# Two adaptive-norm layers mixing SSD, GLA, HGRN and S5, with MLPs

A Trainium2 kernel in Tile, and a series of changes to it. Each change is traced through the code, then its result is given.

The kernel runs two layers on tokens held as 128-partition tiles: the first mixes an SSD scan with GLA, the second HGRN with S5, and each ends in an MLP. Most weights stream through the `wraw` slots and, except for `ada_w`, are split by `wsplit` into a high and a low F32R part, so that `mm3` builds each of their products from three matmuls in PSUM. Most of the modulation table `mod` comes from the generator `ada_steps`: eight turns of matmuls into one PSUM tile `ps`, one turn that copies it to `sb`, and one that transposes `sb` and adds the bias. Such generators (`ad`, `fill`, `s5`) are advanced by `step` between pieces of other work, so their turn counts decide which pools are open when each tile is taken. PSUM is shared as four `psd` and four `pss` slots of one bank each; the scheduler orders readers and writers of every tile and gives slots of a tag in code order.

## The inputs

The reference program's inputs, by name, type and shape:

~~~text
x: float32 [1, 256, 1024]
c: float32 [1, 1024]
ctx: float32 [1, 256, 1024]
c_ctx: float32 [1024]
ada_w: float32 [2, 1024, 6144]
ada_b: float32 [2, 6144]
norm1_w: float32 [2, 1024]
norm2_w: float32 [2, 1024]
ssd_gla_w_in: float32 [1, 1024, 6208]
ssd_conv_w: float32 [1, 3, 3, 2048]
ssd_conv_b: float32 [1, 2048]
ssd_dt_bias: float32 [1, 2, 16]
ssd_a_log: float32 [1, 2, 16]
ssd_d: float32 [1, 16]
ssd_norm_w: float32 [1, 1024]
gla_gate_w: float32 [1, 2, 16, 512]
gla_gate_b: float32 [1, 2, 512]
gla_norm_w: float32 [1, 128]
ssd_gla_w_out: float32 [1, 2048, 1024]
hgrn_s5_w_in: float32 [1, 1024, 5504]
hgrn_lb_logits: float32 [2, 2, 1024]
hgrn_norm_w: float32 [1, 128]
s5_a_re: float32 [1, 2, 24, 64]
s5_a_im: float32 [1, 2, 24, 64]
s5_log_dt: float32 [1, 2, 24]
s5_b_re: float32 [1, 24, 64, 16]
s5_b_im: float32 [1, 24, 64, 16]
s5_c_re: float32 [1, 24, 16, 64]
s5_c_im: float32 [1, 24, 16, 64]
s5_d: float32 [1, 384]
s5_glu_w: float32 [1, 384, 384]
s5_glu_b: float32 [1, 384]
hgrn_s5_w_out: float32 [1, 1408, 1024]
mlp_w1: float32 [2, 1024, 4096]
mlp_w2: float32 [2, 4096, 1024]
final_norm_w: float32 [1024]
~~~

## The kernel

This version passes the check below. Parts that the changes do not touch are left out, as marked.

~~~python
import math
from contextlib import ExitStack
import numpy as np
import concourse.bass as bass
import concourse.tile as tile
from concourse import mybir
F32 = mybir.dt.float32
F32R = mybir.dt.float32r
I32 = mybir.dt.int32
AF = mybir.ActivationFunctionType
ALU = mybir.AluOpType
MUL, ADD, SUB, MIN, MAX = ALU.mult, ALU.add, ALU.subtract, ALU.min, ALU.max
PSUM = bass.MemoryType.PSUM
P = 128
T = 512
DM = 1024
EPS = 1e-6
RAW, HL = 4, 4
PD, PQ = 4, 4
QB, HB = 3, 12
EB, UB = 2, 2
S5R = 3
CB = 4
NALT = 100
NID = 8
DTM = 11
NF = 2
ZN = 3, 1, 2, 2
ADN = 0, 6, 11, 0
WA = 0, 1
QP = -2, 1, 2, 5
VP = -2, -1, 0, -1
GP = -1, 0, 4, 6
SP = -2, -1, 1, 3, 3, 5
def emit(tc, A, out):
    nc = tc.nc
    V, S, G, PE, Q = nc.vector, nc.scalar, nc.gpsimd, nc.tensor, nc.sync
    top = ExitStack()
    def pool(name, bufs=1, side=None, stack=top, space=None):
        kw = dict(name=name, bufs=bufs, reuse_waits="tile")
        if side:
            kw["side"] = side
        if space is not None:
            kw["space"] = space
        return stack.enter_context(tc.tile_pool(**kw))
    cp = pool("const")
    hp = pool("acts")
    wp = pool("weights")
    pd = pool("psd", bufs=PD, space=PSUM)
    pq = pool("pss", bufs=PQ, space=PSUM)
    def tl(p, shape, tag, dt=F32, bufs=None):
        kw = dict(tag=tag, name=tag)
        if bufs is not None:
            kw["bufs"] = bufs
        return p.tile(list(shape), dt, **kw)
    def ps_d():
        return tl(pd, [P, T], "psd")
    def ps_s():
        return tl(pq, [P, T], "pss")
    reload, silus = [], []
    def behind(ins, other):
        tc.add_manual_dep(ins.ins, other.ins.name, mybir.DependencyInfo(
            mybir.DependencyClass.NoSync, mybir.DependencyReason.DATA), reason="one change of tables")
    def act(out_, in_, func, scale=1.0, bias=0.0):
        ins = S.activation(out=out_, in_=in_, func=func, scale=scale, bias=bias)
        if func is AF.Silu:
            silus.append(ins)
        elif reload and func in (AF.Exp, AF.Ln):
            behind(ins, reload[0])
    def tt(eng, o, a, b, op):
        eng.tensor_tensor(out=o, in0=a, in1=b, op=op)
    def ts(eng, o, a, s1, op0, s2=None, op1=None):
        if op1 is None:
            eng.tensor_scalar(out=o, in0=a, scalar1=s1, scalar2=None, op0=op0)
        else:
            eng.tensor_scalar(out=o, in0=a, scalar1=s1, scalar2=s2, op0=op0, op1=op1)
    def stt(eng, o, a, s, b, op0, op1):
        eng.scalar_tensor_tensor(out=o, in0=a, scalar=s, in1=b, op0=op0, op1=op1)
    def mm(o, l, r, start=True, stop=True):
        PE.matmul(o, lhsT=l, rhs=r, start=start, stop=stop, skip_group_check=True)
    def mm3(o, l, r, start, stop):
        mm(o, l[0], r[0], start, False)
        mm(o, l[0], r[1], False, False)
        mm(o, l[1], r[0], False, stop)
    def tr(o, i, rows=P):
        PE.transpose(o, i, ident[:rows, :rows])
    S.preload_act_table_set("natural_log_exp_and_others")
    ones = tl(cp, [P, P], "ones")
# ... lines 89 to 91 left out
    mb = tl(cp, [P, P], "mb")
    def asel(o, i, op, fill, base=0, cm=-1, pat=1):
        G.affine_select(out=o, in_=i, pattern=[[pat, P]], compare_op=op, fill=fill, base=base,
                        channel_multiplier=cm)
    asel(ident, ones, ALU.is_equal, 0.0)
# ... lines 97 to 103 left out
    def cumsum(o, x, d):
        n = x.shape[0]
        o, x = (t_ if d == 0 else t_[:, ::-1] for t_ in (o, x))
        V.tensor_tensor_scan(out=o, data0=rz[:n], data1=x, initial=0.0, op0=MUL, op1=ADD)
    def rows(ap, pat, **kw):
        return ap.rearrange(pat, **kw)
    vA = tl(cp, [P, P], "vA")
    vB = tl(cp, [P, 104], "vB")
    vC = tl(cp, [P, P], "vC")
    cs = tl(cp, [P, 8, 32], "cs")
    mod = [tl(cp, [P, 48, 2], f"mod{l}") for l in range(2)]
    dskip = tl(cp, [P, 16], "dskip")
    dtb = tl(cp, [64, 1], "dtb")
# ... lines 117 to 122 left out
    V.memset(nega, 0.0)
    def row(dst, ap):
        G.dma_start(out=dst, in_=ap)
    rcc = tl(sp, [16, P], "rowcc")
    vc = tl(sp, [P, 16], "vc")
# ... lines 128 to 143 left out
    row(rb[98:101], rows(A["s5_d"], "a (r p) -> (a r) p", p=P))
    row(rb[101:104], rows(A["s5_glu_b"], "a (r p) -> (a r) p", p=P))
    row(rc, conv_rows[0:P])
    for src, dst in (("ssd_dt_bias", dtb), ("ssd_a_log", nega)):
        for d in range(2):
            row(dst[32 * d:32 * d + 16], A[src][0, d].rearrange("(h o) -> h o", o=1))
    row(dskip, A["ssd_d"].broadcast_to([P, 16]))
    def small_t(src, dst, n):
        ps = ps_s()
        tr(ps[:, :n], src[:n], n)
        V.tensor_copy(dst[:, :n], ps[:, :n])
    def sigmoid_(buf):
        act(buf, buf, AF.Exp, scale=-1.0)
        act(buf, buf, AF.Ln, bias=1.0)
        act(buf, buf, AF.Exp, scale=-1.0)
    small_t(rcc, vc, 16)
    cg = tl(sp, [P, 16], "cg")
    ts(V, cg, vc, -44.0, MAX)
    sigmoid_(cg)
    V.memset(cs, 0.0)
    for s in range(2):
        tt(V, cs[:, :, s], vc[:, 8 * s:8 * s + 8], cg[:, 8 * s:8 * s + 8], MUL)
    def conv_w(tap, m):
        r = tap * 16 + m
        return vC[:, r:r + 1] if r < P else vB[:, 64 + r - P:65 + r - P]
    lo_eng = [V]
    lo_n = [0]
    def wtile(W, k0, kt, c0, n):
        raw = tl(wp, [P, kt, n], "wraw", bufs=RAW)
        Q.dma_start(out=raw, in_=W[k0 * P:(k0 + kt) * P, c0:c0 + n].rearrange("(k p) c -> p k c", p=P))
        return wsplit(raw, kt, n)
    def wsplit(raw, kt, n):
        hi = tl(wp, [P, kt, n], "whi", F32R, bufs=HL)
        lo = tl(wp, [P, kt, n], "wlo", F32R, bufs=HL)
        act(hi, raw, AF.Copy)
        eng = lo_eng[lo_n[0] % len(lo_eng)]
        lo_n[0] += 1
        tt(eng, lo, raw, hi, SUB)
        return hi, lo
    def ada_steps(l, g3, scratch):
        ps = ps_s()
        for k in range(8):
            for hf in range(2):
                raw = tl(wp, [P, 1024], "wraw", bufs=RAW)
                c0 = g3 * 2048 + 1024 * hf
                Q.dma_start(out=raw, in_=A["ada_w"][l, k * P:(k + 1) * P, c0:c0 + 1024])
                for g in range(2):
                    gg = 2 * hf + g
                    PE.matmul(ps[32 * gg:32 * gg + 32], lhsT=cs[:, k], rhs=raw[:, g * T:(g + 1) * T],
                              start=(k == 0), stop=(k == 7), skip_group_check=True,
                              tile_position=(0, 32 * gg))
            yield
        sb = scratch()
        act(sb, ps, AF.Copy)
        yield
        p2 = ps_s()
        for b in range(4):
            tr(p2[:, b * P:(b + 1) * P], sb[:, b * P:(b + 1) * P])
        src = p2.rearrange("p (b g r) -> p g b r", b=4, r=32)[:, :, :, 0:2]
        bias = vA[:, l * 48 + g3 * 16:l * 48 + g3 * 16 + 16].rearrange("p (g b) -> p g b", g=4)
        dst = mod[l][:, g3 * 16:g3 * 16 + 16].rearrange("p (g b) s -> p g b s", g=4)
        for s in range(2):
            tt(V, dst[:, :, :, s], src[:, :, :, s], bias, ADD)
        yield
    def ada_all(scratch, *lg):
        for l, g3 in lg:
            yield from ada_steps(l, g3, scratch)
    def step(it, n=1):
        for _ in range(n):
            next(it, None)
    def drain(it):
        for _ in it:
            pass
    def mod_scale(o, l, which, ks):
        j = 8 if which == 1 else 32
        w = vA[:, 96 + 16 * (which - 1) + 8 * l:104 + 16 * (which - 1) + 8 * l]
        for s in range(2):
            stt(V, o[:, ks, s], mod[l][:, j:j + 8, s][:, ks], 1.0, w[:, ks], ADD, MUL)
    HALF = {1: slice(0, 256), 0: slice(256, 512)}
    def norm(pl, src, l, which, t0=0):
        hi = tl(hp, [P, 8, T], "hhi", F32R)
        lo = tl(hp, [P, 8, T], "hlo", F32R)
        rstd, have = {}, set()
        scl = tl(cp, [P, 8, 2], f"ms{l}{which}")
        sh = mod[l][:, 0:8] if which == 1 else mod[l][:, 24:32]
        cut = lambda s: slice(HALF[s].start - t0, HALF[s].stop - t0)
        def stats(s, eng=None):
            ssq = ps_s()
            for k in range(8):
                sq = tl(pl, [P, 256], "nsa" if eng and k == 0 else "nsq", bufs=2)
                act(sq, src(k, cut(s)), AF.Square)
                if eng is None:
                    mm(ssq[:, :256], ones, sq, k == 0, k == 7)
                elif k == 0:
                    acc = sq
                else:
                    tt(eng, acc, acc, sq, ADD)
            if eng:
                mm(ssq[:, :256], ones, acc)
            r = rstd[s] = tl(pl, [P, 256], f"nrs{s}")
            act(r, ssq[:, :256], AF.Ln, scale=1.0 / DM, bias=eps)
            act(r, r, AF.Exp, scale=-0.5)
        def apply(s, ks=slice(0, 8)):
            if ks.start not in have:
                have.add(ks.start)
                mod_scale(scl, l, which, ks)
            a = cut(s)
            for k in range(ks.start, ks.stop):
                xh = tl(pl, [P, 256], "nxh", bufs=3)
                tt(V, xh, src(k, a), rstd[s], MUL)
                sc_, sh_ = scl[:, k, s:s + 1], sh[:, k, s:s + 1]
                act(hi[:, k, a], xh, AF.Identity, scale=sc_, bias=sh_)
                if k % NALT == 0:
                    act(xh, xh, AF.Identity, scale=sc_, bias=sh_)
                else:
                    ts(V, xh, xh, sc_, MUL, sh_, ADD)
                tt(V, lo[:, k, a], xh, hi[:, k, a], SUB)
        return (hi, lo), stats, apply
    def gemm_f(ps, w, xs, first=True, last=True):
        n_ = len(xs)
        for k, x in enumerate(xs):
            mm3(ps, (w[0][:, k], w[1][:, k]), x, first and k == 0, last and k == n_ - 1)
    def by_halves(jobs, mid=None):
        pss = [ps_d() for _ in jobs]
        for s in (1, 0):
            for ps, (w, xs, put) in zip(pss, jobs):
                gemm_f(ps[:, HALF[s]], w, xs(HALF[s]))
                put(s, ps)
            if s == 1 and mid:
                mid()
    def ktiles(x, a=slice(None)):
        return [(x[0][:, k, a], x[1][:, k, a]) for k in range(x[0].shape[1])]
    def gemm_t(W, c0, x, toks, put):
        w = [wtile(W, 4 * i, 4, c0, 256) for i in range(2)]
        for i, pair in enumerate(toks):
            ps = ps_d()
            for j, tok in enumerate(pair):
                t_ = slice(tok * P, (tok + 1) * P)
                for k in range(8):
                    wk = w[k // 4]
                    mm3(ps[:, 256 * j:256 * j + 256], (x[0][:, k, t_], x[1][:, k, t_]),
                        (wk[0][:, k % 4], wk[1][:, k % 4]), k == 0, k == 7)
            put(i, ps)
# ... lines 287 to 293 left out
    def s5_setup(stack, side, eng):
# ... lines 295 to 298 left out
        def sm(shape=(P, 24)):
            n_[0] += 1
            return tl(pl, list(shape), f"v{n_[0]}")
# ... lines 302 to 307 left out
        lr = sm((24, 2, 64))
        V.tensor_copy(lr, ld.to_broadcast([24, 2, 64]))
        bs = [sm((P, 12, 16)) for _ in range(2)]
        crow = [[sm((96, 2, 64)) for _ in range(2)] for _ in range(2)]
        for i, n_k in enumerate(("re", "im")):
            src = A["s5_b_" + n_k][0].rearrange("(a t) p c -> t p a c", t=2)
            for t2 in range(2):
                S.dma_start(out=bs[i][64 * t2:64 * t2 + 64], in_=src[t2])
            src = A["s5_c_" + n_k][0].rearrange("(a t) c p -> a c t p", t=2)
            for a in range(12):
                S.dma_start(out=crow[i][a // 6][16 * (a % 6):16 * (a % 6) + 16], in_=src[a])
        yield
        ps = ps_s()
# ... lines 321 to 325 left out
        MAGIC = 12582912.0
        def rnd(o, x, c):
            ts(V, o, x, c, MUL)
            ts(V, o, o, MAGIC, ADD)
            ts(V, o, o, -MAGIC, ADD)
        def split(c, bits, n):
            r, parts = c, []
            for _ in range(n - 1):
                e_ = math.floor(math.log2(abs(r))) - bits + 1
                q_ = math.floor(r / 2.0 ** e_) * 2.0 ** e_
                parts.append(q_)
                r -= q_
            return parts + [r]
        def minus_k(r, k, parts):
            for c in parts:
                stt(V, r, k, -c, r, MUL, ADD)
# ... lines 342 to 401 left out
        def cmul(orr, oi, ar, ai, br, bi, shape, nbi=None, eng=eng):
            n_e = int(np.prod(shape))
            names = " ".join(f"x{i}" for i in range(len(shape)))
            dims = {f"x{i}": v_ for i, v_ in enumerate(shape)}
            a_, b_ = (tl(plc, [P, 768], n)[:, :n_e].rearrange(f"p ({names}) -> p {names}", **dims) for n in ("cma", "cmb"))
            tt(eng, a_, ar, br, MUL)
            tt(eng, b_, ai, bi, MUL)
            tt(eng, orr, a_, b_, SUB)
            tt(eng, a_, ar, bi if nbi is None else nbi, MUL)
            tt(eng, b_, ai, br, MUL)
            tt(eng, oi, a_, b_, ADD if nbi is None else SUB)
        def pwr(i, j, n):
            cmul(pw[0][:, :, i + 1:i + 1 + n], pw[1][:, :, i + 1:i + 1 + n],
                 pw[0][:, :, 1:1 + n], pw[1][:, :, 1:1 + n],
                 pw[0][:, :, j:j + 1].to_broadcast([P, 24, n]), pw[1][:, :, j:j + 1].to_broadcast([P, 24, n]),
                 (24, n))
# ... lines 418 to 452 left out
        BB = [tl(pl, [P, 24, 16], f"BB{i}") for i in range(2)]
# ... lines 454 to 473 left out
        for d in range(2):
# ... lines 475 to 484 left out
            for a0 in range(0, 12, 4):
                sl = slice(a0, a0 + 4)
                Wt = [tl(pl, [P, 4, 8, 16], f"wt{i}") for i in range(2)]
                CL = [tl(pl, [P, 4, 9, 16], f"cl{i}") for i in range(2)]
# ... lines 489 to 519 left out
    def s5_run(pl, h, dst):
# ... lines 521 to 523 left out
        def put_u(f):
            def put(s, ps):
                a = HALF[s]
                if s == 0:
                    act(usb[:, f], ps[:, a], AF.Copy)
                V.tensor_copy(uj[:, f, :, a.start // 8:a.stop // 8], ps[:, a].rearrange("p (m j) -> p j m", j=8))
            return put
        by_halves([(wtile(W1i, 0, 8, 5120 + P * f, P), lambda a: ktiles(h, a), put_u(f)) for f in range(3)])
        ud = tc.dram_tile([384, 8, 64], F32, name="ud")
        U = tl(pl, [P, 24, 64], "U")
# ... lines 534 to 594 left out
        for t2 in range(2):
            TT = ring()
# ... lines 597 to 603 left out
        for d in range(2):
            for i in range(2):
                CL = ring()
# ... lines 607 to 718 left out
    def dt_proj():
        raw = tl(wp, [P, 8, P], "wraw", bufs=RAW)
        V.memset(raw, 0.0)
        for i, c0 in enumerate((3072, 3088, 5152, 5168)):
            Q.dma_start(out=raw[:, :, 32 * i:32 * i + 16], in_=W0[:, c0:c0 + 16].rearrange("(k p) c -> p k c", p=P))
        w = wsplit(raw, 8, P)
        ps = ps_d()
        gemm_f(ps, w, ktiles(h))
        act(dlr, ps, AF.Copy)
# ... lines 728 to 730 left out
    for m in order:
# ... lines 732 to 742 left out
        stt(V, acc[:, 0:255], src[:, 1:256], conv_w(5, m), acc[:, 0:255], MUL, ADD)
        si = src[:, 256:].rearrange("p (r c) -> p r c", c=64)
        ai = acc[:, 256:].rearrange("p (r c) -> p r c", c=64)
        for dr in (-1, 0, 1):
# ... lines 747 to 759 left out
        if m < 12:
            p2 = ps_s()
            for c in range(4):
                tr(p2[:, c * P:(c + 1) * P], fin[:, c * P:(c + 1) * P])
            dst = xtm[:, :, m * P:(m + 1) * P] if m < 8 else btm[:, :, (m - 8) * P:(m - 7) * P]
            act(dst, p2.rearrange("p (c f) -> p c f", c=4), AF.Copy)
    cv.close()
    x0.close()
    reload.append(S.preload_act_table_set("natural_log_exp_and_others"))
    for ins in silus:
        behind(reload[0], ins)
    tmp = ExitStack()
    tp = pool("dt", stack=tmp, side="right")
# ... lines 773 to 826 left out
    def bcol(t, c, lo_, n, w):
        return t[:, c, lo_:lo_ + n].unsqueeze(2).to_broadcast([P, n, w])
    def state(d, c, prev):
        xw = tl(s2, [P, DM], "xw", bufs=1)
        tt(V, xw.rearrange("p (h d) -> p h d", h=16), xtm[:, c].rearrange("p (h d) -> p h d", h=16),
           bcol(wts, c, 32 * d, 16, 64), MUL)
        o = tl(s2, [P, DM], f"H{d}", bufs=2)
        for hf in range(2):
            ps = ps_s()
            for g in range(2):
                gg = 2 * hf + g
                mm(ps[:, 256 * g:256 * g + 256], btm[:, c, gg * P:(gg + 1) * P], xw[:, gg * 256:gg * 256 + 256])
            oh = o[:, hf * T:(hf + 1) * T]
            if prev is None:
                act(oh, ps, AF.Copy)
            else:
                tt(V, oh.rearrange("p (h d) -> p h d", h=8),
                   prev[:, hf * T:(hf + 1) * T].rearrange("p (h d) -> p h d", h=8),
                   bcol(etot, c, 32 * d + 8 * hf, 8, 64), MUL)
                tt(V, oh, oh, ps, ADD)
        return o
    def scan_out(c, hs):
        S_ps = ps_s()
        for g in range(4):
            mm(S_ps[:, g * P:(g + 1) * P], bT[:, g, c * P:(c + 1) * P], cT[:, g, c * P:(c + 1) * P])
        Ssb = tl(s2, [P, 4, P], "Ssb", bufs=1)
        act(Ssb, S_ps.rearrange("p (g i) -> p g i", g=4), AF.Copy)
        sdt = tl(s2, [P, 4, P], "y", bufs=2)
        tt(V, sdt, Ssb, ident.unsqueeze(1).to_broadcast([P, 4, P]), MUL)
        sd = tl(s2, [P, 4, 1], "sd")
        V.tensor_reduce(out=sd, in_=sdt, axis=mybir.AxisListType.X, op=ADD)
        dsk = tl(s2, [P, 4, 4], "dsk")
        tt(V, dsk, dtm[:, c, 32:48].rearrange("p (g h) -> p g h", g=4), sd.to_broadcast([P, 4, 4]), MUL)
        dsk = dsk.rearrange("p g h -> p (g h)")
        tt(V, dsk, dsk, dskip, ADD)
        for hf in range(2):
            yI = ps_s()
            for g in (2 * hf, 2 * hf + 1):
                R = []
                for d in range(2):
                    R.append(tl(s2, [P, 4, P], f"R{d}", bufs=3))
                    S.dma_start(out=R[d], in_=acd[d, 4 * g:4 * g + 4, c * P:(c + 1) * P].partition_broadcast(P))
                X = R[0]
                for h_ in range(4):
                    act(R[1][:, h_], R[1][:, h_], AF.Identity, bias=lnd[:, c, 32 + 4 * g + h_:33 + 4 * g + h_])
                tt(V, X, X, bcol(lnd, c, 4 * g, 4, P), ADD)
                V.copy_predicated(X, ms.bitcast(I32).unsqueeze(1).to_broadcast([P, 4, P]), R[1])
                act(X, X, AF.Exp)
                tt(V, X, X, Ssb[:, g].unsqueeze(1).to_broadcast([P, 4, P]), MUL)
                for h_ in range(4):
                    hh = 4 * g + h_
                    o_ = (g % 2) * 256 + h_ * 64
                    for q_ in (0, 64):
                        PE.matmul(yI[q_:q_ + 64, o_:o_ + 64], lhsT=X[:, h_, q_:q_ + 64], rhs=xtm[:, c, hh * 64:hh * 64 + 64], start=True, stop=True, skip_group_check=True, tile_position=(0, q_))
                yield
            xs = xtm[:, c, hf * T:(hf + 1) * T]
            xs3 = xs.rearrange("p (h d) -> p h d", h=8)
            tt(V, xs3, xs3, dsk[:, 8 * hf:8 * hf + 8].unsqueeze(2).to_broadcast([P, 8, 64]), MUL)
            tt(V, xs, xs, yI, ADD)
            for d in range(2):
                if hs[d] is None:
                    continue
                yX = ps_s()
                for g in range(2):
                    gg = 2 * hf + g
                    mm(yX[:, 256 * g:256 * g + 256], cT[:, gg, c * P:(c + 1) * P], hs[d][:, gg * 256:gg * 256 + 256])
                t1 = tl(s2, [P, T], "y", bufs=2)
                tt(V, t1.rearrange("p (h d) -> p h d", h=8), yX.rearrange("p (h d) -> p h d", h=8),
                   bcol(eac, c, 32 * d + 8 * hf, 8, 64), MUL)
                tt(V, xs, xs, t1, ADD)
    def silu_ps(pl, ps, tag, bufs):
        sg = tl(pl, [P, T], tag, bufs=bufs)
        ts(V, sg, ps, -44.0, MAX)
        sigmoid_(sg)
        tt(V, sg, sg, ps, MUL)
        return sg
    PAIRS = ((0, 1), (2, 3))
    def two(t):
        return t.rearrange("p (t c) -> p t c", t=2)
    scr = [lambda: tl(s2, [P, T], "y", bufs=2)]
    adn = [0]
    def counted(it):
        for _ in it:
            adn[0] += 1
            yield
    ad = counted(ada_all(lambda: scr[0](), (0, 1), (0, 2)))
    def v_r_proj():
        for ch in range(4):
            def put(i, ps, ch=ch):
                act(vtm[:, 2 * i:2 * i + 2, 256 * ch:256 * ch + 256], two(ps), AF.Copy)
            gemm_t(W0, 4128 + 256 * ch, h, PAIRS, put)
            yield
        for ch in range(4):
            def put(i, ps, ch=ch):
                sg = sr[:, 2 * i:2 * i + 2, 256 * ch:256 * ch + 256]
                ts(V, sg, two(ps), -44.0, MAX)
                sigmoid_(sg)
                tt(V, sg, sg, two(ps), MUL)
            gemm_t(W0, 5184 + 256 * ch, h, PAIRS, put)
            yield
    fill = v_r_proj()
    f1 = state(0, 0, None)
    b1 = state(1, 1, None)
    step(fill)
    def run_out(c, hs):
        for i, _ in enumerate(scan_out(c, hs)):
            if i % 2 == 1:
                step(fill)
    f2 = state(0, 1, f1)
    b2 = state(1, 0, b1)
    run_out(0, (None, b1))
    run_out(1, (f1, None))
    f3 = state(0, 2, f2)
    b3 = state(1, 3, b2)
    run_out(2, (f2, b3))
    run_out(3, (f3, b2))
    vr = fill
    s2s.close()
    ssd.close()
    def both(gens):
        out_, live = [None, None], [0, 1]
        while live:
            for d in list(live):
                try:
                    next(gens[d])
                except StopIteration as e_:
                    out_[d] = e_.value
                    live.remove(d)
        return out_
    def lin_elem(pl, d, gc, q_, k_, kscal, esc, o0, nm):
        no = 4 - o0
        n = no * P
        cumsum(gc, gc, d)
        yield
        g3 = gc.rearrange("p (c t) -> p c t", t=P)
        last, mid = (P - 1, 63) if d == 0 else (0, 64)
        v3 = lambda t, m=no: t[:, :m * P].rearrange("p (c t) -> p c t", t=P)
        ke = tl(pl, [P, T], "ke", bufs=EB)
        ns = 3 if d == 0 else 4
        tt(V, v3(ke, ns), g3[:, :ns, last:last + 1].to_broadcast([P, ns, P]), g3[:, :ns], SUB)
        yield
        act(ke[:, :ns * P], ke[:, :ns * P], AF.Exp, scale=esc)
        gm = tl(pl, [P, n], "gm", bufs=EB)
        tt(V, v3(gm), g3[:, o0:], g3[:, o0:, mid:mid + 1].to_broadcast([P, no, P]), SUB)
        yield
        if kscal is None:
            tt(V, ke[:, :ns * P], ke[:, :ns * P], k_[:, :ns * P], MUL)
        else:
            stt(V, ke[:, :ns * P], k_[:, :ns * P], kscal, ke[:, :ns * P], MUL, MUL)
        qt = tl(pl, [P, n], nm + "qt", bufs=UB)
# ... lines 977 to 982 left out
        el, em = (tl(pl, [P, 4, 1], n_, bufs=2) for n_ in ("el", "em"))
        act(el, g3[:, :, last:last + 1], AF.Exp, scale=esc)
        act(em, g3[:, :, mid:mid + 1], AF.Exp, scale=esc)
        ps = ps_s()
        for i, c in enumerate((0, 1, 2) if d == 0 else (0, 1, 3)):
            tr(ps[:, i * P:(i + 1) * P], ke[:, c * P:(c + 1) * P])
        kd = tl(pl, [P, 384], nm + "kd", bufs=UB)
        act(kd, ps[:, :384], AF.Copy)
        yield
        kl = k_[:, o0 * P:]
        if kscal is None:
            tt(V, kt, kl, kt, MUL)
        else:
# ... lines 996 to 998 left out
    def lin_states(pl, d, kd, el, em, vsl, nh, o0, nm):
# ... lines 1000 to 1002 left out
        for i in range(3):
# ... lines 1004 to 1008 left out
            s_ = tl(pl, [P, P], "su", bufs=3)
            if prev is None:
                act(s_, ps, AF.Copy)
            else:
                stt(V, s_, prev, el[:, c], ps, MUL, ADD)
            prev = s_
            if nx >= o0:
                sts[nx] = tl(pl, [P, P], f"{nm}st{nx}", bufs=UB)
                act(sts[nx], s_, AF.Copy, scale=em[:, nx])
            yield
        return sts
    def att_pair(att, d, slots):
        for i, (r, kt, qt, c0) in enumerate(slots):
            o = i * P
            A_, B_ = slice(c0, c0 + 64), slice(c0 + 64, c0 + P)
            if d == 0:
                mm(att[0:64, o:o + P], kt[r, A_], qt[r, c0:c0 + P])
                mm(att[64:P, o + 64:o + P], kt[r, B_], qt[r, B_])
            else:
                mm(att[0:64, o:o + 64], kt[r, A_], qt[r, A_])
                mm(att[64:P, o:o + P], kt[r, B_], qt[r, c0:c0 + P])
    def masked(pm, d, att, n):
        a3 = att[:, :n * P].rearrange("p (s i) -> p s i", s=n)
        m = (mf if d == 0 else mb).bitcast(I32).unsqueeze(1)
        if d == 0:
            V.copy_predicated(pm[0:64], m[0:64].to_broadcast([64, n, P]), a3[0:64])
            V.copy_predicated(pm[64:P, :, 64:P], m[64:P, :, 64:P].to_broadcast([64, n, 64]), a3[64:P, :, 64:P])
        else:
            V.copy_predicated(pm[0:64, :, 0:64], m[0:64, :, 0:64].to_broadcast([64, n, 64]), a3[0:64, :, 0:64])
            V.copy_predicated(pm[64:P], m[64:P].to_broadcast([64, n, P]), a3[64:P])
    def new_masks(pl, n):
        pm = [tl(pl, [P, n, P], f"pm{d}") for d in range(2)]
        for d in range(2):
            G.memset(pm[d], 0.0)
        return pm
    def lin_out(pl, pm, units, o_dst):
        n = len(units)
        if n == 2:
            a_ = ps_s()
            att = [a_[:, d * 256:] for d in range(2)]
        else:
            att = [ps_s(), ps_s()]
        for d in range(2):
            att_pair(att[d], d, [u_[d] for u_ in units])
        for d in range(2):
            masked(pm[d], d, att[d], n)
        pa = tl(pl, [P, n, P], "pa", bufs=2)
        tt(V, pa, pm[0], pm[1], ADD)
        o = ps_s()
        for i, u_ in enumerate(units):
            os_ = o[:, i * P:(i + 1) * P]
            inter = [x_ for x_ in u_[3:] if x_ is not None]
            for j, (qd_, s_) in enumerate(inter):
                mm(os_, qd_, s_, j == 0, False)
            mm(os_, pa[:, i], u_[2], not inter, True)
        o_dst(o)
    def rstd_small(t_, n):
        act(t_, t_, AF.Ln, scale=1.0 / n, bias=eps)
        act(t_, t_, AF.Exp, scale=-0.5)
    gla = ExitStack()
# ... lines 1069 to 1074 left out
    ssq = tl(g1, [P, 4, 4], "ssqz")
    osq = tl(g1, [P, 4, 8], "osq")
    def z_proj():
        for g in range(4):
            def put(i, ps, g=g):
                sg = silu_ps(g2, ps, "sg", 1)
                ys = xtm[:, 2 * i:2 * i + 2, 256 * g:256 * g + 256]
                tt(V, ys, ys, two(sg), MUL)
                for j in range(2):
                    S.activation(out=sg[:, 256 * j:256 * j + 256], in_=ys[:, j], func=AF.Square,
                                 accum_out=ssq[:, 2 * i + j, g:g + 1])
            gemm_t(W0, 256 * g, h, PAIRS, put)
            yield
        rstd_small(ssq, 256)
        for c in range(4):
            y3 = xtm[:, c].rearrange("p (g f) -> p g f", g=4)
            tt(V, y3, y3, ssq[:, c].unsqueeze(2).to_broadcast([P, 4, 256]), MUL)
        yield
    def vr_z():
        yield from vr
        yield from z_proj()
    fill = vr_z()
    def gla_w(t_):
        return [wtile(W0, 0, 8, c0 + P * t_, P) for c0 in (3104, 3616)]
    def gla_in(t_, ws):
        qk = []
        for w, sc in zip(ws, (0.125, 1.0)):
            ps = ps_d()
            gemm_f(ps, w, ktiles(h))
            d_ = tl(g2, [P, T], "gq" if sc != 1.0 else "gk", bufs=QB)
            act(d_, ps, AF.Copy, scale=sc)
            qk.append(d_)
        def chain(d):
            ps = ps_s()
            b0 = 64 + 32 * d
            mm(ps, gw[b0:b0 + 16, t_ * P:(t_ + 1) * P], dlr[b0:b0 + 16])
            gb = vB[:, 24 + 4 * d + t_:25 + 4 * d + t_]
            e1 = tl(g2, [P, T], "ge1", bufs=2)
            act(e1, ps, AF.Abs, bias=gb)
            yield
            act(e1, e1, AF.Exp, scale=-1.0)
            yield
            act(e1, e1, AF.Ln, bias=1.0)
            lg = tl(g2, [P, T], "gc", bufs=2)
            ts(V, lg, ps, gb, ADD, 0.0, MIN)
            yield
            tt(V, lg, lg, e1, SUB)
            yield
            nm = f"g{d}"
            qt, kt, kd, el, em = yield from lin_elem(g2, d, lg, qk[0], qk[1], None, 1.0 / 16.0, 0, nm)
            sts = yield from lin_states(g2, d, kd, el, em, lambda c, hh: vtm[:, c, (2 * t_ + hh) * P:(2 * t_ + hh + 1) * P],
                                        2, 0, nm)
            return qt, kt, sts
        return both([chain(d) for d in range(2)])
    def gla_out(t_, el_):
        for hh in range(2):
            units = []
            r = slice(64 * hh, 64 * hh + 64)
            hd_ = 2 * t_ + hh
            hs_ = slice(hd_ * P, (hd_ + 1) * P)
            for c in range(4):
                cs_ = slice(c * P, (c + 1) * P)
                un = [(r, el_[0][1], el_[0][0], c * P), (r, el_[1][1], el_[1][0], c * P), vtm[:, c, hs_]]
                for d in range(2):
                    s_ = el_[d][2].get(c)
                    un.append(None if s_ is None else (el_[d][0][r, cs_], s_[r]))
                units.append(un)
            def put(o, hs_=hs_, hd_=hd_):
                o3 = o.rearrange("p (c f) -> p c f", c=4)
                ov = vtm[:, :, hs_]
                sq = tl(g2, [P, 4, P], "pa", bufs=2)
                for c in range(4):
                    S.activation(out=sq[:, c], in_=o3[:, c], func=AF.Square, accum_out=osq[:, c, hd_:hd_ + 1])
                tt(V, ov, o3, sr[:, :, hs_], MUL)
                rstd_small(osq[:, :, hd_:hd_ + 1], 128)
                tt(V, ov, ov, osq[:, :, hd_:hd_ + 1].to_broadcast([P, 4, P]), MUL)
            lin_out(g2, pmask, units, put)
    scr[0] = lambda: tl(g2, [P, T], "ge1", bufs=2)
    cur = gla_in(0, gla_w(0))
    wn = gla_w(1)
    for t_ in range(4):
        step(fill, ZN[t_])
        nxt = gla_in(t_ + 1, wn) if t_ < 3 else None
        wn = gla_w(t_ + 2) if t_ < 2 else None
        step(ad, ADN[t_])
        if t_ == 3:
            drain(fill)
            step(ad, max(0, 10 - adn[0]))
        gla_out(t_, cur)
        cur = nxt
    gla.close()
    lo_eng[:] = [V]
    WO = A["ssd_gla_w_out"][0]
    mgs = ExitStack()
    mg = pool("mixg", stack=mgs, side="right")
    scr[0] = lambda: tl(mg, [P, T], "adasb")
    for part, src in enumerate((xtm, vtm)):
        if part == 0:
            mx = [tl(hp, [P, 8, T], n, F32R) for n in ("hhi", "hlo")]
        else:
            mx = [tl(mg, [P, 8, T], n, F32R) for n in ("mgh", "mgl")]
        for f in range(8):
            ps = ps_s()
            for c in range(4):
                tr(ps[:, c * P:(c + 1) * P], src[:, c, f * P:(f + 1) * P])
            nw = vB[:, 16 + f:17 + f] if part == 0 else vB[:, 96:97]
            act(mx[0][:, f], ps, AF.Copy, scale=nw)
            stt(V, mx[1][:, f], ps, nw, mx[0][:, f], MUL, SUB)
        if part == 0:
            xT = tl(xp, [P, 8, T], "xtm")
            S.dma_start(out=xT, in_=xd.rearrange("k p t -> p k t"))
        def add_out(m):
            def put(s, ps):
                a = HALF[s]
                stt(V, xT[:, m, a], ps[:, a], mod[0][:, 16 + m, s:s + 1], xT[:, m, a], MUL, ADD)
            return put
        nf = 8 if part == 0 else 4
        for m in range(nf):
            step(ad, WA[part])
            w = wtile(WO, 8 * part, 8, m * P, P)
            ps = ps_d()
            gemm_f(ps, w, ktiles(mx))
            for s in (1, 0):
                add_out(m)(s, ps)
    drain(ad)
    np_ = ExitStack()
    n1 = pool("norm", stack=np_)
# ... lines 1202 to 1209 left out
    def relu2(pl, ps, n, sq_eng):
        r = tl(pl, [P, T], "mr", bufs=2)[:, :n]
        act(r, ps, AF.Relu)
        tt(sq_eng, r, r, r, MUL)
        hi, lo = (tl(pl, [P, n], t, F32R, bufs=HB) for t in ("hidh", "hidl"))
        act(hi, r, AF.Copy)
        tt(V, lo, r, hi, SUB)
        return hi, lo
    def mlp(pl, l, h, x, extra, mid):
        W1, W2 = A["mlp_w1"][l], A["mlp_w2"][l]
        hid = {}
        def up(k):
            w = wtile(W1, 0, 8, k * P, P)
            ps = ps_d()
            gemm_f(ps, w, ktiles(h))
            hid[k] = relu2(pl, ps, T, V)
            step(extra)
        def add_out(m):
            def put(s, ps):
                a = HALF[s]
                stt(V, x[:, m, a], ps[:, a], mod[l][:, 40 + m, s:s + 1], x[:, m, a], MUL, ADD)
            return put
        def keep(k):
            def put(s, ps):
                if s == 0:
                    hid[k] = relu2(pl, ps, T, V)
            return put
# ... lines 1237 to 1239 left out
        for q in range(4):
# ... lines 1241 to 1243 left out
            for m in range(4 if q == 3 else 8):
# ... lines 1245 to 1247 left out
                for s in (1, 0):
                    add_out(m)(s, ps)
                step(extra)
            for k in range(8 * q + 12, min(8 * q + 16, 32)):
                up(k)
# ... lines 1253 to 1258 left out
    def background():
        ad = ada_all(lambda: tl(mp, [P, T], "mr", bufs=2), (1, 0), (1, 1), (1, 2))
        for i in range(30):
            step(s5i)
            yield
            step(ad)
            yield
        for _ in s5i:
            yield
        s5s.close()
    np_ = ExitStack()
    def next_norm():
        n1 = pool("norm", stack=np_)
        r = norm(n1, lambda k, a: xT[:, k, a], 1, 1)
        nn.extend(r)
        r[1](1, G)
        r[2](1)
# ... lines 1276 to 1292 left out
    s5 = s5_run(pool("s5run", stack=sx, side="right"), h, ym)
    lo_eng[:] = [V]
    step(s5)
    hg = ExitStack()
    h1 = pool("hgrn", stack=hg)
# ... lines 1298 to 1310 left out
    ts(V, omlb, lb, -1.0, MUL, 1.0, ADD)
    osq = tl(h1, [P, 2, 8], "osq1")
    def q_proj(ch):
        ps = ps_d()
        for mi in range(2):
            w = wtile(W1i, 0, 8, 256 * ch + P * mi, P)
            gemm_f(ps[:, 256 * mi:256 * mi + 256], w, ktiles(hl))
        q_ = qs[:, 2 * ch:2 * ch + 2]
        ts(V, q_, two(ps), -44.0, MAX)
        sigmoid_(q_)
        tt(V, q_, q_, two(ps), MUL)
    def v_proj(ch):
        def put(i, ps):
            act(vtm[:, 2 * i:2 * i + 2, 256 * ch:256 * ch + 256], two(ps), AF.Copy)
        gemm_t(W1i, 1024 + 256 * ch, h, PAIRS, put)
    def g_proj(ch):
        def put(i, ps):
            g_ = sgl[:, :, 256 * ch:256 * ch + 256]
            ts(V, g_, two(ps), -44.0, MAX)
            sigmoid_(g_)
            tt(V, g_, g_, two(ps), MUL)
        gemm_t(W1i, 4096 + 256 * ch, h, ((2, 3),), put)
    def hgrn_in(hd_):
        def chain(d):
            r = 8 * d + hd_
            w = wtile(W1i, 0, 8, 2048 + P * r, P)
            ps = ps_d()
            gemm_f(ps, w, ktiles(h))
            E = tl(h2, [P, T], "hE", bufs=2)
# ... lines 1340 to 1342 left out
            L = tl(h2, [P, T], "hL", bufs=2)
# ... lines 1344 to 1356 left out
        return both([chain(d) for d in range(2)])
    def hgrn_out(hd_, res):
        units = []
        hs_ = slice(hd_ * P, (hd_ + 1) * P)
# ... lines 1361 to 1366 left out
        def put(o):
            sq = tl(h2, [P, 2, P], "pa", bufs=2)
            for c in range(2):
                S.activation(out=sq[:, c], in_=o[:, c * P:(c + 1) * P], func=AF.Square,
                             accum_out=osq[:, c, hd_:hd_ + 1])
            rstd_small(osq[:, :, hd_:hd_ + 1], 128)
            for c in range(2):
                stt(V, vtm[:, 2 + c, hs_], o[:, c * P:(c + 1) * P], osq[:, c, hd_:hd_ + 1], sgl[:, c, hs_], MUL, MUL)
        lin_out(h2, pmask, units, put)
    def projs(slot):
        for f_, at in ((q_proj, QP), (v_proj, VP), (g_proj, GP)):
            for ch in range(4):
                if at[ch] == slot:
                    f_(ch)
        for a_ in SP:
            if a_ == slot:
                step(s5)
# ... lines 1384 to 1388 left out
    def y_out(b):
        w = wtile(WO, 8, 3, 256 * b, 256)
        for i in range(2):
            gemm_f(po[b][:, HALF[1 - i]], [w_[:, :, i * P:(i + 1) * P] for w_ in w], ktiles(ym), i == 0, False)
    cur = hgrn_in(0)
    WO = A["hgrn_s5_w_out"][0]
# ... lines 1395 to 1411 left out
    def head_out(f):
        ps = ps_s()
        for c in range(2):
            tr(ps[:, c * P:(c + 1) * P], vtm[:, 2 + c, f * P:(f + 1) * P])
        act(mx[0][:, f], ps[:, :256], AF.Copy, scale=vB[:, 97:98])
        stt(V, mx[1][:, f], ps[:, :256], vB[:, 97:98], mx[0][:, f], MUL, SUB)
# ... lines 1418 to 1490 left out
_INS = ['x', 'c', 'ctx', 'c_ctx', 'ada_w', 'ada_b', 'norm1_w', 'norm2_w', 'ssd_gla_w_in', 'ssd_conv_w', 'ssd_conv_b',
# ... lines 1492 to 1494 left out
def kernel(**inputs):
# ... lines 1496 to 1499 left out
    for name in _INS:
        a = np.ascontiguousarray(inputs[name])
        arrays[f"in_{name}_dram"] = a
        A[name] = nc.dram_tensor(f"in_{name}_dram", a.shape, mybir.dt.from_np(a.dtype), kind="ExternalInput").ap()
    out = nc.dram_tensor("out_0_dram", (1, 256, DM), F32, kind="ExternalOutput").ap()
# ... lines 1505 to 1509 left out
~~~

## The check

Each version is built for the chip and then run in the instruction-level simulator with its race detector on. The run must end, and the outputs must be finite and agree with the reference within bounds. A version can fail by a data race (a PSUM bank conflict among them), a semaphore race, a deadlock, NaN or inf, wrong values, a read of memory that it has not written, or a refusal by the build. The simulator fills memory that was never written with NaN and refuses most reads of bytes that still belong to an earlier tile. Tile gives a tile its slot at its first write; tiles of one tag take their slots in the order in which the code first writes them, while other ready work may be reordered; a deadlock over slots is found when the kernel is built.

## Change 1, to the kernel above

~~~diff
--- before.py
+++ after.py
@@ -26,7 +26,7 @@
 DTM = 11
 NF = 2
 ZN = 3, 1, 2, 2
-ADN = 0, 6, 11, 0
+ADN = 2, 5, 5, 0
 WA = 0, 1
 QP = -2, 1, 2, 5
 VP = -2, -1, 0, -1
@@ -187,11 +187,10 @@
                 raw = tl(wp, [P, 1024], "wraw", bufs=RAW)
                 c0 = g3 * 2048 + 1024 * hf
                 Q.dma_start(out=raw, in_=A["ada_w"][l, k * P:(k + 1) * P, c0:c0 + 1024])
-                for g in range(2):
-                    gg = 2 * hf + g
-                    PE.matmul(ps[32 * gg:32 * gg + 32], lhsT=cs[:, k], rhs=raw[:, g * T:(g + 1) * T],
-                              start=(k == 0), stop=(k == 7), skip_group_check=True,
-                              tile_position=(0, 32 * gg))
+                for g in range(4):
+                    PE.matmul(ps[32 * g:32 * g + 32, 256 * hf:256 * hf + 256], lhsT=cs[:, k],
+                              rhs=raw[:, 256 * g:256 * g + 256], start=(k + hf == 0), stop=(k + hf == 8),
+                              skip_group_check=True, tile_position=(0, 32 * g))
             yield
         sb = scratch()
         act(sb, ps, AF.Copy)
@@ -199,11 +198,12 @@
         p2 = ps_s()
         for b in range(4):
             tr(p2[:, b * P:(b + 1) * P], sb[:, b * P:(b + 1) * P])
-        src = p2.rearrange("p (b g r) -> p g b r", b=4, r=32)[:, :, :, 0:2]
-        bias = vA[:, l * 48 + g3 * 16:l * 48 + g3 * 16 + 16].rearrange("p (g b) -> p g b", g=4)
-        dst = mod[l][:, g3 * 16:g3 * 16 + 16].rearrange("p (g b) s -> p g b s", g=4)
-        for s in range(2):
-            tt(V, dst[:, :, :, s], src[:, :, :, s], bias, ADD)
+        for hf in range(2):
+            o_ = g3 * 16 + 8 * hf
+            src = p2[:, 256 * hf:256 * hf + 256].rearrange("p (b g r) -> p g b r", b=2, r=32)[:, :, :, 0:2]
+            bias = vA[:, l * 48 + o_:l * 48 + o_ + 8].rearrange("p (g b) -> p g b", g=4)
+            dst = mod[l][:, o_:o_ + 8].rearrange("p (g b) s -> p g b s", g=4)
+            tt(V, dst, src, bias.unsqueeze(3).to_broadcast([P, 4, 2, 2]), ADD)
         yield
     def ada_all(scratch, *lg):
         for l, g3 in lg:
~~~

ada_steps now spreads each raw over four 256-column matmuls into one half of ps with a single start per quadrant, mod is read back in that layout, and ADN becomes 2, 5, 5, 0. Two things are to be checked: whether the hf = 1 columns, whose first matmul lacks start, begin from cleared written-bits, and whether src, bias and dst index the same 128-column block of mod.

`start=(k + hf == 0)` is true once per quadrant, for the hf = 0 matmul of k = 0. It writes 256 columns, but a start clears the written-bits of the whole 2 KiB bank on its 32 partitions, and `ps`, 512 fp32 columns wide, is exactly that bank. The hf = 1 matmul of the same g writes the same tile, so the scheduler keeps it second, and matmuls complete in order. It finds columns 256 to 511 clear and overwrites them; k = 1 to 7 then add in both halves.

Column 256 * hf + 128 * b + p of quadrant g holds block 8 * hf + 2 * g + b. The transposes put its row s at `p2` column 256 * hf + 128 * b + 32 * g + s, which is what `src` names as (g, b, s). `bias` and `dst` start at `o_`, which is g3 * 16 + 8 * hf, and index 2 * g + b: the same block.

With ADN the count of `ad` goes 2, 7, 12. Turns 9 and 10, which write and read the first `sb`, fall in one call while ge1 is open; the second `sb` is taken from adasb.

Verdict: it passes the check.

Result: the version passed the check.

## Change 2, on top of change 1

~~~diff
--- before.py
+++ after.py
@@ -26,7 +26,7 @@
 DTM = 11
 NF = 2
 ZN = 3, 1, 2, 2
-ADN = 2, 5, 5, 0
+ADN = 2, 5, 4, 0
 WA = 0, 1
 QP = -2, 1, 2, 5
 VP = -2, -1, 0, -1
@@ -189,7 +189,7 @@
                 Q.dma_start(out=raw, in_=A["ada_w"][l, k * P:(k + 1) * P, c0:c0 + 1024])
                 for g in range(4):
                     PE.matmul(ps[32 * g:32 * g + 32, 256 * hf:256 * hf + 256], lhsT=cs[:, k],
-                              rhs=raw[:, 256 * g:256 * g + 256], start=(k + hf == 0), stop=(k + hf == 8),
+                              rhs=raw[:, 256 * g:256 * g + 256], start=(k == 0), stop=(k == 7),
                               skip_group_check=True, tile_position=(0, 32 * g))
             yield
         sb = scratch()
~~~

The ada_steps matmuls now take start=(k == 0) and stop=(k == 7) in both column halves of ps, and the third entry of ADN falls from 5 to 4. Two things are to be checked: whether the k = 0 product of each half is still in the sum when its k = 1 matmul lands, and whether no sb in ge1 still awaits its transposes when gla.close() runs.

For quadrant g at k = 0, hf = 0 writes columns 0 to 255 of `ps` with start. Next hf = 1 writes columns 256 to 511 of the same bank and the same 32 partitions, again with start. The Trainium skill, "PSUM — Partial Sum Buffer", states that a start clears the bits over the whole 2 KiB bank on the quadrants written, not only over its own columns. The data of columns 0 to 255 stays, but their bits are now clear.

At k = 1 the hf = 0 matmul carries no start, finds clear bits and overwrites. The k = 0 product of that half is gone, and its sum holds seven of eight terms; the hf = 1 half keeps all eight. Every group of 16 blocks that `ada_steps` fills in `mod` thus has blocks 0 to 7 wrong.

The count of `ad` goes 2, 7, 11. Turns 8 to 11 are one call at t_ = 2, so `sb` is written at turn 9 and transposed at turn 10, both before `gla.close()`; the next `sb` comes from adasb. The build has no obstacle there, and the short sums reach both norms of layer 1, as shift (columns 0 to 7) or scale (32 to 39), and the gates in columns 16 to 23.

Verdict: it gives wrong values.

Result: the version gave wrong values.

~~~text
output 0 (1, 256, 1024): relative error 1.535e-01 (under 2e-2 is asked for); farthest at (0, 57, 141): 1.508615255355835 for 0.15227200090885162
~~~

## Change 3, to the kernel above

~~~diff
--- before.py
+++ after.py
@@ -187,11 +187,10 @@
                 raw = tl(wp, [P, 1024], "wraw", bufs=RAW)
                 c0 = g3 * 2048 + 1024 * hf
                 Q.dma_start(out=raw, in_=A["ada_w"][l, k * P:(k + 1) * P, c0:c0 + 1024])
-                for g in range(2):
-                    gg = 2 * hf + g
-                    PE.matmul(ps[32 * gg:32 * gg + 32], lhsT=cs[:, k], rhs=raw[:, g * T:(g + 1) * T],
-                              start=(k == 0), stop=(k == 7), skip_group_check=True,
-                              tile_position=(0, 32 * gg))
+                for g in range(4):
+                    PE.matmul(ps[32 * g:32 * g + 32, 256 * hf:256 * hf + 256], lhsT=cs[:, k],
+                              rhs=raw[:, 256 * g:256 * g + 256], start=(k + hf == 0), stop=(k + hf == 8),
+                              skip_group_check=True, tile_position=(0, 32 * g))
             yield
         sb = scratch()
         act(sb, ps, AF.Copy)
~~~

ada_steps now spreads each raw over four 256-column matmuls, one per quadrant of ps, with hf choosing the column half and start given only at k + hf == 0. Two things are to be checked: whether the src, bias and dst views that fill mod match the placement of column blocks in ps, and whether the hf = 1 columns start from cleared written-bits.

The matmul of (hf, g) takes columns 256 * g to 256 * g + 255 of a raw that starts at column 1024 * hf of the group, and writes them to quadrant g at column 256 * hf. In 128-column blocks, quadrant g at column block b, with b from 0 to 3, holds block 8 * (b // 2) + 2 * g + b % 2. The read-back is untouched: `src` takes `p2` as (b g r) with b=4, and `bias` and `dst` are split as (g b) with g=4, which is index 4 * g + b.

The two agree only for g = 0 with b = 0, 1 and g = 3 with b = 2, 3. For g = 0, b = 2 block 8 lands in column 2 of the group. So 12 of the 16 columns get another block's product, added to their own bias. With g3 = 0 this mixes shifts and scales.

At the second place the start of k = 0, hf = 0 clears the whole bank on quadrant g, and the hf = 1 matmul follows it into the same tile and overwrites. All eight k accumulate there; the sums are right but stored under wrong indices, so `norm` and the output gates use modulation of other channels.

Verdict: it gives wrong values.

Result: the version gave wrong values.

~~~text
output 0 (1, 256, 1024): relative error 5.903e-01 (under 2e-2 is asked for); farthest at (0, 116, 871): -3.4944567680358887 for 1.4233521223068237
~~~

## Change 4, on top of change 1

~~~diff
--- before.py
+++ after.py
@@ -930,8 +930,7 @@
     step(fill)
     def run_out(c, hs):
         for i, _ in enumerate(scan_out(c, hs)):
-            if i % 2 == 1:
-                step(fill)
+            step(fill if i % 2 == 1 else ad)
     f2 = state(0, 1, f1)
     b2 = state(1, 0, b1)
     run_out(0, (None, b1))
~~~

run_out now steps ad on the even turns of scan_out, where it formerly did nothing, and still steps fill on the odd ones. Two things are to be checked: whether the pss slots suffice while the ps of ada_steps stays live across scan_out and gla_in, and whether each sb comes from a pool that stays open until its transposes have read it.

`scan_out` yields four times, so each of the four `run_out` calls steps `ad` twice: eight turns, all k of the first `ps`. That `ps` stays live until turn 9, after gla_in(1) in the code. Beside it, `scan_out` has one `pss` tile at a time, since `S_ps` is copied before `yI` begins and `yI` is added before `yX`. In `gla_in` each of two chains has one, read before its next. `lin_out` has two `att`, read by `masked` before `o` is first written. The most live at once is 1 + 2 = 3 of PQ = 4, and one bank per tile keeps the open group's bits undisturbed.

The scratch is chosen when `scr[0]()` is called, at turns 9 and 19. ADN gives 2 at t_ = 0, which is turns 9 and 10; 5 at t_ = 1, turns 11 to 15; 5 at t_ = 2, turns 16 to 20. By turn 9 `scr[0]` names ge1 in g2. Each `sb` is written and transposed within one `step` call, and all 20 turns end before `gla.close()`. Later steps of `ad` do nothing.

Verdict: it passes the check.

Result: the version passed the check.

## Change 5, to the kernel above

~~~diff
--- before.py
+++ after.py
@@ -1142,14 +1142,16 @@
             def put(o, hs_=hs_, hd_=hd_):
                 o3 = o.rearrange("p (c f) -> p c f", c=4)
                 ov = vtm[:, :, hs_]
+                act(ov, o3, AF.Copy)
                 sq = tl(g2, [P, 4, P], "pa", bufs=2)
-                for c in range(4):
-                    S.activation(out=sq[:, c], in_=o3[:, c], func=AF.Square, accum_out=osq[:, c, hd_:hd_ + 1])
-                tt(V, ov, o3, sr[:, :, hs_], MUL)
+                tt(G, sq, ov, ov, MUL)
+                tt(G, ov, ov, sr[:, :, hs_], MUL)
+                V.tensor_reduce(out=osq[:, :, hd_:hd_ + 1], in_=sq, axis=mybir.AxisListType.X, op=ADD)
                 rstd_small(osq[:, :, hd_:hd_ + 1], 128)
                 tt(V, ov, ov, osq[:, :, hd_:hd_ + 1].to_broadcast([P, 4, P]), MUL)
             lin_out(g2, pmask, units, put)
     scr[0] = lambda: tl(g2, [P, T], "ge1", bufs=2)
+    lo_eng[:] = [V, V, G]
     cur = gla_in(0, gla_w(0))
     wn = gla_w(1)
     for t_ in range(4):
~~~

The put of gla_out now copies o3 into ov, squares and gates on G, and sums squares with V.tensor_reduce, while lo_eng gives G every third wsplit subtraction during the GLA part. Two things are to be checked: whether sq is formed from ov after the copy and before the product with sr replaces it, and whether every operand handed to G lies in SBUF.

`act(ov, o3, AF.Copy)` writes `ov` on S. `tt(G, sq, ov, ov, MUL)` reads it, `tt(G, ov, ov, sr[:, :, hs_], MUL)` reads and overwrites it, and `V.tensor_reduce` reads `sq`. All name tiles, so the scheduler orders the copy before the square, and the square's read before the gated write. `sq` therefore holds squares of the plain output. The reduction over the last axis of [P, 4, P] fills the same four `osq` columns, each a sum of 128 squares, which `rstd_small` scales by 1/128. The last product multiplies the gated `ov` by that factor.

The Trainium skill, "PSUM — Partial Sum Buffer", says that GpSimd cannot touch PSUM and that PSUM has eight banks of 2 KiB. `pd` and `pq` take four each. `o3` is the PSUM view, and only S reads it here. `vtm` is a matmul operand and `sr` spans four chunks of 1024 columns, too large for any `psd` or `pss` tile, so both lie in SBUF, as does `sq` from g2. In `wsplit`, `raw`, `hi` and `lo` all come from `wp`, an SBUF pool. Every operand of G is reachable.

Verdict: it passes the check.

Result: the version passed the check.

## Change 6, to the kernel above

~~~diff
--- before.py
+++ after.py
@@ -26,7 +26,7 @@
 DTM = 11
 NF = 2
 ZN = 3, 1, 2, 2
-ADN = 0, 6, 11, 0
+ADN = 2, 5, 5, 0
 WA = 0, 1
 QP = -2, 1, 2, 5
 VP = -2, -1, 0, -1
@@ -930,8 +930,7 @@
     step(fill)
     def run_out(c, hs):
         for i, _ in enumerate(scan_out(c, hs)):
-            if i % 2 == 1:
-                step(fill)
+            step(fill if i % 2 == 1 else ad)
     f2 = state(0, 1, f1)
     b2 = state(1, 0, b1)
     run_out(0, (None, b1))
~~~

run_out now steps ad on the even turns of scan_out as well as fill on the odd ones, and ADN becomes 2, 5, 5, 0. Two things are to be checked: whether each sb of ada_steps is written and read while the pool that scr[0] names is open, and whether the pss slots suffice while an unfinished ps is held through scan_out and gla_in.

One `ada_steps` takes ten turns: eight of k, turn 9 with `sb = scratch()` and its copy, turn 10 with the transposes. `scan_out` yields four times, so four `run_out` calls give `ad` eight turns, none of which reaches `scratch()`; the pool s2 is not used for it. After that `scr[0]` names ge1. ADN adds 2 at t_ = 0, turns 9 and 10, then 5 and 5, which end at turn 20 with turns 19 and 20 in the call at t_ = 2. Both `sb` tiles are written and read inside one call, before `gla.close()`.

`ps` of the first group is live from the first even turn to turn 9; the second from turn 11 to turn 19. Around it, `scan_out` reads `S_ps`, `yI` and `yX` one after another. The two chains of `gla_in` hold one `pss` tile each, and `lin_out` holds two `att` until `masked` has read them, then `o`. The peak is 1 + 2 = 3 of four slots. Each `pss` tile is its own bank, so the held sums keep their written-bits.

Verdict: it passes the check.

Result: the version passed the check.
